# A change to a kernel

A Trainium2 kernel in raw Bass. Each change is traced through the code before it is run; then its result is given, and at the end why.

## The inputs

From the reference program:

~~~python
D_MODEL = 1024
BATCH = 1
SEQ = 256
DEPTH = 4
CTX_LEN = 256
GRID_W = 64
N_MIXERS = 3
WIDTH = D_MODEL
POOL_WINDOWS = (2, 4, 8, 16)
N_POOL_GROUPS = 4
POOL_GROUP = WIDTH // N_POOL_GROUPS
HEAD_DIM = 64
N_HEADS = WIDTH // HEAD_DIM
WIN_ROWS_MAX = 8
WIN_COLS = 16
CONV_WIDTH = 3
EPS = 1e-6
N_POOL_LAYERS = (DEPTH + 2) // 3
N_NA_LAYERS = (DEPTH + 1) // 3
N_CONV_LAYERS = DEPTH // 3
DEPTH_2 = 2
CHUNK = 64
D_HEAD = 64
QBLOCK = 128
ROPE_THETA = 10000.0
A_HEADS = 4
A_DV = 2 * D_HEAD
B_HEADS = 8
B_LOOKBACK = 8
B_BAND = (B_LOOKBACK + 1) * CHUNK
B_MAX_REL = 256
B_REL_SIZE = CHUNK + B_MAX_REL
C_HEADS = 4
C_DV = 2 * D_HEAD
N_BRANCH = 3
D_FF = 2816
A_QK = A_HEADS * 2 * D_HEAD
A_V = A_HEADS * A_DV
B_QKV = B_HEADS * D_HEAD
C_QK = C_HEADS * D_HEAD
C_V = C_HEADS * C_DV
SPLITS = (A_QK, A_QK, A_V, B_QKV, B_QKV, B_QKV, C_QK, C_QK, C_V, C_V, N_BRANCH * D_MODEL)
IN_COLS = sum(SPLITS)
_drawn_inputs = setup_inputs
def setup_inputs(seed=0):
    out = dict(first_inputs(seed))
    for name, value in second_inputs(seed + 1).items():
        if name != "x":
            out[name + "_2"] = value
    return out
def setup_inputs(seed=0):
    import zlib
    import numpy as np
    out = dict(_drawn_inputs(seed))
    spreads = {}
    factors = {'norm_g': 2.746,
     'na_rpb': 8.0,
     'conv_db': 8.0,
     'ffn1_norm_2': 3.905,
     'a_q_norm_2': 7.157,
     'a_k_norm_2': 6.998,
     'a_lambda_k1_2': 3.426,
     'a_subln_2': 13.165,
     'b_q_norm_2': 8.0,
     'b_k_norm_2': 8.0,
     'c_out_norm_2': 6.845,
     'ffn2_norm_2': 3.981,
     'b_rel_bias_2': 3.465}
    for name, (base, spread) in spreads.items():
        noise = np.random.default_rng([zlib.crc32(name.encode()), seed]).standard_normal(out[name].shape)
        drawn = base * np.exp(spread * noise) if base else spread * noise
        out[name] = __import__('jax').numpy.asarray(drawn.astype(out[name].dtype))
    for name, factor in factors.items():
        out[name] = (out[name] * factor).astype(out[name].dtype)
    return out
~~~

## The kernel

This version passes the check below. Parts that the changes do not touch are left out, as marked.

~~~python
from contextlib import ExitStack
import concourse.bass as bass
from concourse import mybir
F32 = mybir.dt.float32
F32R = mybir.dt.float32r
ALU = mybir.AluOpType
ACT = mybir.ActivationFunctionType
AX = mybir.AxisListType
P = 128
D = 1024
SEQ = 256
NT = SEQ // P
# ... lines 13 to 52 left out
NA_ROW = 7680
NA_ORDER = (0, 4, 5, 2, 3, 1, 6, 7)
NA_EARLY, NA_LATE = (0, 1), (2, 3)
NA_TURN_BANK = (6, 7, 3, 3)
NA_UNITS = 16
NA_SQUARED = (0, 2, 4, 6, 8, 10)
NA_Z_BANK = (3, 5, 6, 7)
NA_INV = 16
REL_PITCH = 3072
CV_ORDER = (2, 4, 3, 5, 0, 6, 1, 7)
CV_Z_BANK, CV_P_BANK = (4, 6, 4, 6), (6, 7, 6, 7)
CV_TAP_BANK = 5
MIX_ORDER = (1, 0, 4, 3, 2, 5, 6, 7, 8, 9, 10, 11, 12, 13, 14)
MIX_COPIED, MIX_SILU, MIX_ROPED = (4, 5, 7), 8, 6
MIX_TURNS = ((AK, 4), (AK + 256, 6), (AQ, 0), (AQ + 256, 2), (BK, 12), (BK + 256, 14), (BQ, 8), (BQ + 256, 10), (CK, 18), (CQ, 16))
MIX_TURN_AT = {13: (2, 3), 19: (6, 7), 31: (8, 9)}
MIX_UNITS, MIX_SOFT, MIX_FIRST = 10, 8, 16
MIX_B = 4
MAP_KEPT, MAP_PLACED = {4: 25, 5: 27, 6: 31, 7: 32}, {4: 26, 5: 28, 6: 32, 7: 33}
MIX_DELAYED = 6
MIX_Y = {1: (41, 4, 8, 12), 0: (45, 6, 0, 4), 2: (49, 4, 16, 20)}
MERGED_BANK = (0, 1, 4, 5)
MIX_SCRATCH, MIX_DECAY = GATES, GATES + 2560
MIX_STAT = (16, 0, 48, 32)
Y_STAT = 48
PLAN = [("p0_in", 16, 4), ("p0_grp", 2, 0), ("p0_out", 8, 2), ("na_in", 32, 8), ("na_out", 8, 2),
        ("cv_in", 32, 8), ("cv_out", 8, 2), ("p3_in", 16, 4), ("p3_grp", 2, 0), ("p3_out", 8, 2)]
for _l in range(LAYERS):
    PLAN += [(f"f1_in{_l}", 44, 11), (f"f1_down{_l}", 22, 2), (f"mix_in{_l}", 60, 15), (f"branch{_l}", 12, 6),
             (f"mix_out{_l}", 8, 2), (f"f2_in{_l}", 44, 11), (f"f2_down{_l}", 22, 2)]
G0, B0, GN = {}, {}, {}
_g = _b = 0
for _name, _ng, _nb in PLAN:
    G0[_name], B0[_name], GN[_name] = _g, _b, _ng
    _g, _b = _g + _ng, _b + _nb
GROUPS = _g
def conditions(a):
    return 2 if a < ADA_COLS + 4 else 1
def ada_of(stage, n):
    return {g - 4 * n: a for g, a in ADA_AT.get(stage, {}).items() if g // 4 == n}
class Signal:
    def __init__(self, sem, name, marks):
        self.sem, self.name, self.n, self.marks = sem, name, 0, marks
    def one(self, what):
        self.n += 1
        self.marks[self.name, what] = self.n
        return 1
    def count(self, what):
        return self.marks.get((self.name, what), 1)
def on(base, step, i):
    return base if i is None else i * step + base
def free(ap, dims, at=0):
    return bass.AP(ap.tensor, ap.offset + at, [list(ap.ap[0])] + [list(d) for d in dims])
def program(nc, I, out, marks):
# ... lines 107 to 113 stand in the diff
            return ctx.enter_context(nc.sbuf_tensor(name, shape, dt))
        def sem(name):
            return ctx.enter_context(nc.semaphore(name))
        raw = sb("raw", [P, SLOTS, SLOT])
        w_hi = sb("w_hi", [P, SLOTS, SLOT], F32R)
        w_lo = nc.alloc_sbuf_tensor_at("w_lo", [P, SLOTS, SLOT], F32R, offset=nc.lookup_mloc(raw).addr)
        act_rows = sb("act_rows", [P, 2 * KC + 24, SEQ])
        full = sb("full", [P, 2048])
        x_res = sb("x_res", [P, NT, D])
        proj = sb("proj", [P, NT * IN_COLS])
        bias = sb("bias", [P, 3072])
        pt = sb("pt", [P, 2048])
        ident = sb("ident", [P, P])
        diag_mask = sb("diag_mask", [P, 2 * P])
        na_mask = sb("na_mask", [P, SEQ])
        cols = sb("cols", [P, NCOL])
        mods = sb("mods", [P, DEPTH * 24, 2])
        gains = sb("gains", [P, DEPTH, 2, KC])
        cond = sb("cond", [P, KC, 32])
        pick = sb("pick", [P, 33])
        rope = sb("rope", [P, 2, NT, HD])
        head_gain = sb("head_gain", [P, 2, HD])
        mix_cols = sb("mix_cols", [P, 8])
        lam = sb("lam", [P, 8])
        stat = sb("stat", [P, 64])
        rstat = sb("rstat", [P, 64])
        gate_cols = sb("gate_cols", [P, 32])
        warm = sb("warm", [P, 16])
        eps = warm[:, 15:16]
        act_rows_r = nc.alloc_sbuf_tensor_at("act_rows_r", [P, 2 * KC + 24, SEQ], F32R, offset=nc.lookup_mloc(act_rows).addr)
        xt_hi, xt_lo = ([act_rows_r[:, (2 * s + low) * KC:(2 * s + low + 1) * KC, :] for s in range(2)] for low in range(2))
        qt, qk_hi = act_rows[:, 2 * KC:2 * KC + 24, :], act_rows_r[:, 2 * KC:2 * KC + 24, :]
        proj_r = nc.alloc_sbuf_tensor_at("proj_r", [P, NT * IN_COLS], F32R, offset=nc.lookup_mloc(proj).addr)
        ps = ctx.enter_context(nc.psum_tensor("ps", [P, 8, 512], F32))
        raw_in = [sem(f"raw_in{s}") for s in range(SLOTS)]
        ada_in = [[sem(f"ada_in{u}{k}") for k in range(4)] for u in range(2)]
        ada_used, ada_turned, ada_read = sem("ada_used"), sem("ada_turned"), sem("ada_read")
        ada_part, ada_totalled = sem("ada_part"), sem("ada_totalled")
        hi_done = sem("hi_done")
        lo_done = sem("lo_done")
        group_used = sem("group_used")
        acc_free = [sem("acc_free0"), sem("acc_free1")]
        param_in, x_in, ctx_in, const_in = sem("param_in"), sem("x_in"), sem("ctx_in"), sem("const_in")
        bias_in = [sem("bias_in0"), sem("bias_in1")]
        scratch_in, rel_in = sem("scratch_in"), sem("rel_in")
        gate_kept, gate_in = sem("gate_kept"), [sem("gate_in0"), sem("gate_in1")]
        bias_masked = sem("bias_masked")
        table_in = sem("table_in")
        final_gain_in = sem("final_gain_in")
        decay_in = sem("decay_in")
        na_kept, na_placed = sem("na_kept"), sem("na_placed")
        maps_kept, maps_in = ([sem(f"{n}{k}") for k in range(2)] for n in ("maps_kept", "maps_in"))
        out_done = sem("out_done")
        pe_done, act_done, dve_done = sem("pe_done"), sem("act_done"), sem("dve_done")
        pe_s, act_s, dve_s, part_s = (Signal(x, n, marks) for x, n in ((pe_done, "pe"), (act_done, "act"), (dve_done, "dve"), (ada_part, "part")))
# ... lines 169 to 174 left out
        def ada_slot(k, a):
            if ada_place(a):
                return proj[:, 8192 + k * 1024:8192 + (k + 1) * 1024]
            return (pt[:, 0:1024], pt[:, 1024:2048], bias[:, 2048:3072], free(proj[:, 0:1], [[1, 1024]], 14336))[k]
# ... lines 179 to 202 left out
        def na_out_bank(u):
            return 3 if u == NA_SQUARED[-1] else 2 if u < NA_UNITS - 3 else 4
        def na_due(i):
            return [u for u in range(NA_UNITS - 1) if u + (5 if u in NA_SQUARED else 3) == i]
        def na_last_of(k):
            return 4 * k + 2 if 4 * k + 2 in NA_SQUARED else 4 * k + 3
# ... lines 209 to 291 left out
        def _(sp):
            sent = [0]
            def send(src, dst_shape, i=None):
                g = sent[0]
                slot, prev = g % SLOTS, g - SLOTS
                if prev >= 0:
                    sp.wait_ge(group_used, on(prev + 1, 8, i))
                dst = free(raw[:, slot, 0:1], dst_shape)
                sp.dma_start(dst, src).then_inc(raw_in[slot], 16)
                sent[0] += 1
            def ada_weights(a, some=range(4)):
                v = I["ada_w"][ADA_ORDER[a] // ADA_COLS].rearrange("(c p) n -> p c n", p=P)
                for k in some:
                    before = a - 2 if a <= ADA_PAIRED else a - 1
                    if before >= 0:
                        sp.wait_ge(ada_used, 4 * before + k + 1)
                    n0 = (ADA_ORDER[a] % ADA_COLS) * 512
                    sp.dma_start(free(ada_slot(k, a), [[512, 2], [1, 512]]), v[:, 2 * k:2 * k + 2, n0:n0 + 512])\
                      .then_inc(ada_in[ada_place(a)][k], 16)
            def load_bias(hp):
                if hp >= 2:
                    sp.wait_ge(bias_masked, hp - 1)
                for h in range(2):
                    for rq in range(2):
                        src = bass.AP(na_rows.tensor, (2 * hp + h) * RPB_HEAD + (5 - rq) * RPB_C + 15, [[NA_ROW - 1, GRID_W], [1, RPB_SPAN]])
                        sp.dma_start(bias_windows(hp, [[1, RPB_SPAN]], h * 256, slice(64 * rq, 64 * rq + 64)), src).then_inc(bias_in[hp % 2], 16)
            def keep_map(l, i):
                sp.wait_ge(dve_done, dve_s.count(("map_t", l, i)))
                if maps_before(l, i):
                    sp.wait_ge(maps_in[i % 2], 64 * maps_before(l, i))
                sp.dma_start(map_rows[i % 2], map_squares(i, [[1, 768]])).then_inc(maps_kept[i % 2], 16)
            def place_map(l, i):
                sp.wait_ge(maps_kept[i % 2], 16 * (maps_before(l, i) + 1))
                sp.wait_ge(pe_done, pe_s.count(("ao", l, i - 2)))
                for kq in range(4):
                    src = bass.AP(map_rows.tensor, i % 2 * P * 768 + 192 * kq, [[768, 32], [32 * 768, 4], [1, 192]])
                    sp.dma_start(map_turned(i, [[192, 4], [1, 192]], 0, slice(32 * kq, 32 * kq + 32)), src).then_inc(maps_in[i % 2], 16)
            def narrow(w, blocks, nw, stage=None, prev=None, order=None, layer=None):
                v = w.rearrange("(c p) n -> p c n", p=P)
                def groups(n0, n, i=None):
                    for j in range(n * 4):
                        b = on(n0 + j // 4, 2, i)
                        c = (j % 4) * 2
                        send(v[:, c:c + 2, bass.ds(b * nw, nw)], [[nw, 2], [1, nw]], i)
                if stage:
                    for g in range(4 * blocks):
                        b, c = order[g // 4] if order else g // 4, (g % 4) * 2
                        send(v[:, c:c + 2, b * nw:(b + 1) * nw], [[nw, 2], [1, nw]])
                        if stage == "p0_in" and g == 1:
                            sp.dma_start(free(proj[:, 0:1], [[D, NT], [1, D]], CTX_RES),
# ... lines 342 to 344 left out
                        if g == 7 and prev:
                            for nb in range(2):
                                x_made(sp, prev, 1, nb)
                        if stage == "na_in" and g == 12:
                            sp.wait_ge(scratch_in, 16)
                            load_bias(0)
                            load_bias(1)
                        if stage == "na_in" and g == 16:
                            keep_gates(1)
                        for a in ada_sent(stage, g):
                            ada_weights(a)
                        if layer is not None:
                            for i in range(MIX_B, MIX_SOFT):
                                if g == SLOTS + MAP_PLACED[i]:
                                    place_map(layer, i)
                                if g == SLOTS + MAP_KEPT[i]:
                                    keep_map(layer, i)
                    return
                if blocks >= 4:
                    with sp.Fori(0, blocks // 2) as i:
                        groups(0, 2, i)
                    sent[0] += 8 * (blocks // 2 - 1)
                if blocks % 2:
                    groups(blocks - 1, 1)
            def wide(w, chunks):
                k = chunks // 8
                if k > 1:
                    with sp.Fori(0, k) as i:
                        for j in range(8):
                            send(w[bass.ds(i * 1024 + j * P, P), :], [[1, D]], i)
                    sent[0] += 8 * (k - 1)
                elif k:
                    for j in range(8):
                        send(w[j * P:(j + 1) * P, :], [[1, D]])
                for j in range(8 * k, chunks):
                    send(w[j * P:(j + 1) * P, :], [[1, D]])
            def send_table(dst, src):
                sp.dma_start(dst, src).then_inc(table_in, 16)
            def tables_of(l, part):
                if part == 0:
                    for k, name in enumerate(("a_q_norm_2", "a_k_norm_2")):
                        send_table(head_gain[:, k, :], bass.AP(I[name].tensor, l * HD, [[0, P], [1, HD]]))
                    for k, name in enumerate(("b_q_norm_2", "b_k_norm_2")):
                        for p in (0, HD):
                            send_table(mix_cols[p:p + HD, k:k + 1], bass.AP(I[name].tensor, l * HD, [[1, HD], [1, 1]]))
                if part == 1:
                    for h in range(4):
                        send_table(mix_cols[:, 2 + h:3 + h], bass.AP(I["c_out_norm_2"].tensor, l * 512 + h * P, [[1, P], [1, 1]]))
                    send_table(mix_cols[:, 6:7], bass.AP(I["a_subln_2"].tensor, l * 128, [[1, P], [1, 1]]))
                    sp.wait_ge(rel_in, 32 * (l + 1))
                    send_table(free(bias[:, 0:1], [[P, 8], [1, P]], 0), bass.AP(rel_rows.tensor, l * P * REL_PITCH + 256,
                                                                            [[REL_PITCH - 1, P], [REL_HEAD, 8], [1, P]]))
                if part == 2:
                    for k, name in enumerate(("a_lambda_q1_2", "a_lambda_k1_2", "a_lambda_q2_2", "a_lambda_k2_2")):
                        send_table(free(qt[:, 0:1, 0:1], [[1, HD]], 22 * SEQ + k * HD), bass.AP(I[name].tensor, l * HD, [[0, P], [1, HD]]))
                    send_table(free(bias[:, 0:1], [[SEQ, 8], [1, SEQ]], 1024), bass.AP(rel_rows.tensor, l * P * REL_PITCH + 128,
                                                                              [[REL_PITCH - 1, P], [REL_HEAD, 8], [1, SEQ]]))
            def keep_rel(l):
                for o, n in ((0, REL_ROW), (REL_ROW, REL_PITCH - REL_ROW)):
# ... lines 404 to 419 stand in the diff
                    sp.dma_start(bass.AP(gate_scratch.tensor, 2 * D * l + 32 * j, [[P, 2 * KC], [1, 32]]),
                                 gate_cols[32 * j + 16:32 * j + 32, :]).then_inc(gate_kept, 16)
            def gate_rows(l, slots, free_at):
                sp.wait_ge(gate_kept, gates_kept(l))
                sp.wait_ge(ada_used, free_at)
                for s, (where, o) in enumerate(slots):
                    sp.dma_start(free(where[:, 0:1], [[P, KC], [1, P]], o),
                                 bass.AP(gate_scratch.tensor, 2 * D * l + P * s, [[0, P], [2 * P, KC], [1, P]])).then_inc(gate_in[s], 16)
            def pool_weights(j, stage, prev=None):
                narrow(I["pool_w_in"][j], 4, 512, stage, prev, POOL_ORDER)
                keep_gates(3 * j)
                grp = I["pool_w_grp"][j].rearrange("g (c p) n -> p g c n", p=P)
                for h in range(2):
                    send(grp[:, 2 * h:2 * h + 2], [[512, 2], [256, 2], [1, 256]])
                wide(I["pool_w_out"][j], 8)
                gate_rows(3 * j, ((pt, 0), (pt, D))[:2 - j], 4 * max(ADA_AT[stage].values()) + 2)
            ada_weights(0)
            ada_weights(1, (0, 1))
            sp.wait_ge(param_in, 16 * PARAMS)
            ada_weights(1, (2, 3))
            pool_weights(0, "p0_in")
            narrow(I["na_w_in"][0], 8, 512, "na_in", "p0_out", NA_ORDER)
            for j in range(8):
                squared = 2 * j - 2 in NA_SQUARED
                if squared:
                    keep_squares(2 * j - 2)
                if j < 6:
                    load_bias(j + 2)
                send(I["na_w_out"][0][j * P:(j + 1) * P, :], [[1, D]])
                if squared:
                    place_squares(2 * j - 2)
            sp.wait_ge(na_kept, 16 * len(NA_SQUARED))
            gate_rows(1, ((bias, 2048),), 4 * max(ADA_AT["na_in"].values()) + 3)
            keep_gates(2)
            narrow(I["conv_w_in"][0], 8, 512, "cv_in", "na_out", CV_ORDER)
            wide(I["conv_w_out"][0], 8)
            gate_rows(2, ((pt, 0),), 4 * max(ADA_AT["cv_in"].values()) + 1)
            pool_weights(1, "p3_in", "cv_out")
            for l in range(LAYERS):
                def ffn_weights(gate, up, down, tables=False):
                    vg, vu = (w.rearrange("(c p) n -> p c n", p=P) for w in (gate, up))
                    for pair in range(FF_PAIRS):
                        for v in (vg, vu):
                            for c in range(0, KC, 2):
                                send(v[:, c:c + 2, pair * 512:(pair + 1) * 512], [[512, 2], [1, 512]])
                        if tables and pair == 0:
                            keep_rel(l)
                        if tables and pair < 3:
                            tables_of(l, pair)
                    for c in range(0, KC, 4):
                        for v in (vg, vu):
                            send(v[:, c:c + 4, FF_PAIRS * 512:FF], [[FF_REST, 4], [1, FF_REST]])
                    wide(down, FF // P)
                ffn_weights(I["ffn1_w_gate_2"][l], I["ffn1_w_up_2"][l], I["ffn1_w_down_2"][l], tables=True)
                narrow(I["w_in_2"][l], 15, 512, f"mix_in{l}", order=MIX_ORDER, layer=l)
# ... lines 475 to 482 left out
            for t, nb in ((0, 0), (0, 1), (1, 0)):
                half = slice(nb * 512, (nb + 1) * 512)
                x_made(sp, last_sum, t, nb)
                sp.dma_start(tile_rows[:, t, half], x_res[:, t, half]).then_inc(out_done, 16)
            quarter = slice(512, 768)
            sp.wait_ge(dve_done, dve_s.count(("last_quarter", 0)))
            sp.dma_start(tile_rows[:, 1, quarter], x_res[:, 1, quarter]).then_inc(out_done, 16)
            sp.wait_ge(out_done, 80)
        @block.gpsimd
        def _(pool):
# ... lines 493 to 497 left out
            def masked(hp):
# ... lines 499 to 501 left out
                for t in range(NT):
                    last = pool.tensor_tensor(free(bias[:, 0:1], [[512, 2], [GRID_W, 4], [1, GRID_W]], (hp % 2) * 1024 + t * SEQ),
# ... lines 504 to 523 left out
        def _(act):
# ... lines 525 to 538 left out
            for name, r, n in (("c", 0, 8), ("c_ctx", 8, 8), ("ffn1_norm_2", C_FFN1, 16), ("mix_norm_2", C_MIX, 16),
                               ("ffn2_norm_2", C_FFN2, 16), ("pool_scale", C_PSCALE, 16), ("conv_dw", C_DW, 24),
                               ("conv_db", C_DB, 8)):
                load(proj[r:r + n, 0:P], bass.AP(I[name].tensor, 0, [[P, n], [1, P]]), param_in)
            load(proj[0:96, P:2 * P], bass.AP(I["ada_b"].tensor, 0, [[P, 96], [1, P]]), param_in)
            load(proj[96:128, P:2 * P], bass.AP(I["norm_g"].tensor, 0, [[P, 32], [1, P]]), param_in)
# ... lines 545 to 549 left out
            def rms(key, t, src):
# ... lines 551 to 553 left out
                act.activation(rstat[:, t:t + 1], stat[:, t:t + 1], ACT.Sqrt, bias=eps[:],
# ... lines 555 to 557 left out
            def rms_halves(key, prev, t, ahead=0, some=(0, 1)):
# ... lines 559 to 568 left out
                act.activation(rstat[:, t:t + 1], stat[:, 2 * t + 1:2 * t + 2], ACT.Sqrt, bias=stat[:, 8 + t:9 + t],
# ... lines 570 to 576 left out
            def gained(key, t, u, l):
                n = KC // units_of(t)
                act.wait_ge(pe_done, pe_s.count(("tp", key, t, u)))
                for f in range(u * n, (u + 1) * n):
                    v = ps[:, turn_bank(key, t, u), (f % n) * P:(f % n + 1) * P]
                    last = act.activation(v, v, ACT.Identity, scale=gains[:, l, t // 2, f:f + 1],
                                          bias=mods[:, 24 * l + f, t // 2:t // 2 + 1])
# ... lines 584 to 635 left out
            def pool_layer(name, j, streams):
# ... lines 637 to 663 left out
                for n in range(3):
                    if streams == 1 and n == 0:
                        split(1)
                        load(free(bias[:, 0:1], [[1, 2048]]), I["bands"], table_in)
                        load(free(qt[:, 0:1, 0:1], [[1, D]]), bass.AP(I["final_g"].tensor, 0, [[0, P], [1, D]]), final_gain_in)
# ... lines 669 to 671 left out
                    if n == 2:
                        if streams > 1:
                            load(na_rows[:, 0:NA_HEADS * RPB_HEAD], bass.AP(I["na_rpb"].tensor, 0, [[0, GRID_W], [1, NA_HEADS * RPB_HEAD]]),
# ... lines 675 to 701 left out
                    for f in range(8):
                        high_of_z(f)
                split(4)
            def na_high(k):
                act.wait_ge(pe_done, pe_s.count(("tp", "naq", 0, k)))
                act.activation(qk_hi[:, 2 * k:2 * k + 2, :], ps[:, NA_TURN_BANK[k], :].rearrange("p (c n) -> p c n", c=2),
                               ACT.Copy, scale=0.125).then_inc(act_done, act_s.one(("qk_hi", "na", k)))
            def na_keys_high(n):
                act.wait_ge(group_used, G0["na_in"] + 4 * n + 4)
                for hp in range(4 * n - 12, 4 * n - 8):
                    act.activation(keys_high(hp), ps[:, keys_bank(hp), :].rearrange("p (s n) -> p s n", s=2),
                                   ACT.Copy).then_inc(act_done, act_s.one(("keys", hp)))
            def na_z_high(k):
                act.wait_ge(dve_done, dve_s.count(("na_z", k)))
                act.wait_ge(group_used, end_of("na_in") + 1)
                act.activation(xt_hi[0][:, 2 * k:2 * k + 2, :], ps[:, NA_Z_BANK[k], :].rearrange("p (c n) -> p c n", c=2),
                               ACT.Copy).then_inc(act_done, act_s.one(("xhi", "naz", 0, k)))
            def na_gate(n):
                g = G0["na_in"] + 4 * n
                act.wait_ge(group_used, g + 4)
                act.activation(pj(3 * D + (n - 6) * 512, 512, NA_COLS), ps[:, 0:2, :], ACT.Tanh,
                               scale=0.5).then_inc(act_done, act_s.one(("na_tanh", n)))
            def na_layer():
                for n in range(3):
                    split(4)
                split(2)
                na_keys_high(3)
                split(2)
                na_keys_high(4)
                split(4)
                na_high(0)
                na_high(1)
                for i in range(NA_UNITS + 2):
                    if i < NA_UNITS:
                        act.wait_ge(pe_done, pe_s.count(("na_s", i)))
                        if i - 3 in NA_SQUARED:
                            act.wait_ge(dve_done, dve_s.count(("na_sq", i - 3)))
                        elif i >= 3:
                            act.wait_ge(pe_done, pe_s.count(("na_t", i - 3, 1)))
                        act.activation(na_rows_of(i, [[512, 2], [1, 256]], 256), ps[:, 4:6, 256:512],
                                       ACT.Copy).then_inc(act_done, act_s.one(("na_c", i)))
                    if 1 <= i <= NA_UNITS:
                        u = i - 1
                        act.wait_ge(dve_done, dve_s.count(("na_m", u)))
                        for c in range(2):
                            e = na_rows_of(u, [[1, 512]], c * 512)
                            m, r = (u % 4) * 2 + c, 8 + (u % 4) * 2 + c
                            act.activation(e, e, ACT.Exp, bias=stat[:, m:m + 1],
                                           accum_out=stat[:, r:r + 1]).then_inc(act_done, act_s.one(("na_e", u, c)))
                    if i in (7, 15):
                        na_gate(6 + i // 8)
                    if i == NA_UNITS:
                        na_z_high(0)
                    if i >= 2:
# ... lines 756 to 762 stand in the diff
                        if i == NA_UNITS:
                            na_z_high(1)
                        if i % 2 == 0:
                            split(1)
                    if 1 <= i <= len(NA_LATE):
                        na_high(NA_LATE[i - 1])
                split(3)
                act.wait_ge(dve_done, dve_s.count(("na_half", 3)))
                act.wait_ge(acc_free[(B0["na_in"] + 7) % 2], reads(B0["na_in"] + 7))
                for t in range(NT):
                    for h in range(4):
                        v = pj(4 * D - SEQ + h * HD, HD, NA_COLS, t=t)
                        r = NA_INV + 24 + 4 * t + h
                        last = act.activation(v, v, ACT.Copy, scale=rstat[:, r:r + 1])
                last.then_inc(act_done, act_s.one(("na_g", 3)))
                split(1)
                na_z_high(2)
                na_z_high(3)
            def conv_layer():
                g, b = G0["cv_in"], B0["cv_in"]
                def high_of_p(k):
                    act.wait_ge(dve_done, dve_s.count(("full", "cvp", 0, k)))
                    act.activation(xt_hi[1][:, 2 * k:2 * k + 2, :], ps[:, CV_P_BANK[k], :].rearrange("p (c n) -> p c n", c=2),
                                   ACT.Copy).then_inc(act_done, act_s.one(("xhi", "cvp", 0, k)))
                for n in range(8):
                    split(4)
                    if n == 7:
                        high_of_p(0)
                        high_of_p(1)
                        split(2)
                    if n in (5, 7):
                        act.wait_ge(group_used, g + 4 * n + 3 + 1)
                        act.activation(pj(CV_ORDER[n] * 512, 512, NA_COLS), ps[:, 2 * ((b + n) % 2):2 * ((b + n) % 2) + 2, :],
                                       ACT.Silu).then_inc(acc_free[(b + n) % 2], 1)
                split(1)
                high_of_p(2)
                high_of_p(3)
                split(1)
            def ffn(name, l):
                stage = f"{name}_in{l}"
                g, b = G0[stage], B0[stage]
                late = (name, l) == ("f1", 0)
                def pair(n, i=None, ahead=0):
                    split(4 - ahead, i)
                    act.wait_ge(group_used, on(g + 8 * n + 3 + 1, 8, i))
                    rows = pj(0, FF, FF)[:, :, bass.ds(on(n * 512, 512, i), 512)]
                    if late:
                        for t in range(NT):
                            last = act.activation(rows[:, t], ps[:, 2 * (b % 2) + t, :], ACT.Silu, scale=rstat[:, t:t + 1])
                    else:
                        last = act.activation(rows, ps[:, 2 * (b % 2):2 * (b % 2) + 2, :], ACT.Silu)
                    last.then_inc(acc_free[b % 2], 1)
                    split(4, i)
                key = f"{name}h{l}"
# ... lines 817 to 846 left out
            def mix(l):
# ... lines 848 to 857 left out
                def root(n):
                    act.wait_ge(dve_done, dve_s.count(("hss", l, n)))
                    c = MIX_STAT[n]
                    act.activation(rstat[:, c:c + 16], stat[:, c:c + 16], ACT.Sqrt, bias=eps[:],
# ... lines 862 to 870 left out
                def exponents(i):
                    act.wait_ge(dve_done, dve_s.count(("am", l, i)))
                    for c in range(2):
                        for t in range(NT):
                            e = mix_rows_of(i, [[1, (t + 1) * P]], c, t * P)
                            k = (i % 4) * 4 + c * 2 + t
                            act.activation(e, e, ACT.Exp, bias=stat[:, k:k + 1],
# ... lines 878 to 902 left out
                for G in range(60):
# ... lines 904 to 935 left out
                    if G == 41:
                        act.wait_ge(dve_done, dve_s.count(("ya_ss", l)))
                        act.wait_ge(dve_done, dve_s.count(("yc_ss", l)))
                        act.activation(rstat[:, Y_STAT:Y_STAT + 16], stat[:, Y_STAT:Y_STAT + 16], ACT.Sqrt, bias=eps[:],
# ... lines 940 to 972 left out
            load(free(bias[:, 0:1], [[1, 2048]]), I["bands"], const_in)
# ... lines 974 to 993 left out
            def both_roots(t):
                act.wait_ge(act_done, act_s.count(("fin_xg", t, 1)))
                act.wait_ge(dve_done, dve_s.count(("fin_b", t)))
                act.activation(rstat[:, t:t + 1], stat[:, 5 + 2 * t:6 + 2 * t], ACT.Sqrt, bias=stat[:, 12 + t:13 + t],
# ... lines 998 to 1031 left out
        def _(pe):
# ... lines 1033 to 1263 left out
            def pool_layer(name, l, streams):
# ... lines 1265 to 1268 left out
                def pooled(k):
                    for s in range(streams):
                        bank = pooled_bank(streams, k, s)
                        read_out(bank)
                        for c in range(2):
                            for t in range(NT):
                                lo, hi = ((0, P + POOL_REACH), (P - POOL_REACH, SEQ))[t]
                                last = pe.matmul(ps[:, bank, c * SEQ + lo:c * SEQ + hi],
                                                 free(proj[:, 0:1], [[1, P]], POOL_TOKENS + (2 * s + t) * 512 + (2 * k + c - 4) * P),
                                                 free(bias[:, 0:1], [[1, hi - lo]], k * 512 + t * SEQ + lo), start=t == 0, stop=t == 1,
# ... lines 1279 to 1364 left out
            def na_values(u):
                if u in NA_SQUARED:
                    pe.wait_ge(na_placed, 64 * (u // 2 + 1))
# ... lines 1368 to 1372 left out
                for k in range(4):
                    for c in range(2):
# ... lines 1375 to 1380 left out
                        maps = na_placed_rows([[256, 4], [1, 32]], 32 * (4 * c + k)) if u in NA_SQUARED else pt[:, o:o + P]
# ... lines 1382 to 1384 left out
            def na_layer():
# ... lines 1386 to 1435 left out
                for i in range(NA_UNITS + 2):
# ... lines 1437 to 1450 left out
                    if i >= 2 and i - 2 not in NA_SQUARED:
# ... lines 1452 to 1696 left out
        def _(dve):
# ... lines 1698 to 1848 left out
            def gated_sum(stage, key, t, nb):
# ... lines 1850 to 1853 left out
                rows, o = (bias, 2048) if key == "na" else (pt, (t // 2) * D)
# ... lines 1855 to 1967 left out
                    for s in range(streams):
                        to = free(proj[:, 0:1], [[1, 1024]], (0 if n else POOL_TOKENS) + s * 1024)
                        last = dve.tensor_copy(to, pair_of(b + n, s))
                    last.then_inc(acc_free[(b + n) % 2], 1)
                if streams > 1:
                    ada_sums(name + "_in", 3, 2 * streams, lambda: pooled_low(0))
                else:
                    pooled_low(0)
                pooled_low(1)
                pooled_low(2)
                ada_turns(name + "_in", 3, 2 * streams)
                pooled_low(3)
                if streams > 1:
                    for f in range(8):
                        z_made(f)
                        if f:
                            z_low(f - 1)
                    z_low(7)
                else:
                    z_made(1)
                    for f in (3, 5, 7):
                        z_made(f)
                        z_low(f - 3)
                        z_low(f - 2)
                    z_low(6)
                    z_low(7)
            def na_layer():
                g, b = G0["na_in"], B0["na_in"]
                for n in range(6):
                    ada_beside("na_in", n, 4)
                    if n == 5:
                        for k in NA_EARLY:
                            low_of_qk("na", k)
                    if n in (3, 4):
                        for hp in range(4 * n - 12, 4 * n - 8):
                            dve.wait_ge(act_done, act_s.count(("keys", hp)))
                            last = dve.tensor_tensor(keys_low(hp), ps[:, keys_bank(hp), :].rearrange("p (s n) -> p s n", s=2),
                                                     keys_high(hp).bitcast(F32), ALU.subtract)
                    else:
                        dve.wait_ge(group_used, g + 4 * n + 3 + 1)
                        last = dve.tensor_copy(pj(NA_ORDER[n] * 512, 512, NA_COLS), pair_of(b + n))
                    if n in (1, 2):
                        last = dve.tensor_copy(pj((n + 1) * 512, 512, 2048, at=NA_CTX), pair_of(b + n, 1))
                    last.then_inc(acc_free[(b + n) % 2], 1)
                def values(u):
                    dve.wait_ge(pe_done, pe_s.count(("na_out", u)))
                    dve.tensor_copy(pj((u // 4) * SEQ + (u % 2) * P, P, NA_COLS, t=(u // 2) % 2),
                                    ps[:, na_out_bank(u), 0:P]).then_inc(dve_done, dve_s.one(("na_o", u)))
                def turned(u):
                    if u in NA_SQUARED:
                        dve.wait_ge(act_done, act_s.count(("na_e", u, 1)))
                        if u:
                            dve.wait_ge(na_kept, 16 * (u // 2))
                        dve.transpose(free(bias[:, 0:1], [[32, 8], [256, 4], [1, 32]], 2048),
# ... lines 2022 to 2028 stand in the diff
                    at = NA_INV + u // 4 * 8 + u % 2 * 4 + u // 2 % 2 * 2
                    dve.reciprocal(rstat[:, at:at + 2], stat[:, 8 + (u % 4) * 2:10 + (u % 4) * 2]).then_inc(dve_done, dve_s.one(("na_r", u)))
                    if u == NA_UNITS - 1:
                        dve.wait_ge(dve_done, dve_s.count(("na_r", u)))
                        r = rstat[:, NA_INV + 24:NA_INV + 32]
                        dve.tensor_scalar(r, r, 0.5, None, ALU.mult).then_inc(dve_done, dve_s.one(("na_half", 3)))
                def gate_made(n):
                    v = pj(3 * D + (n - 6) * 512, 512, NA_COLS)
                    dve.wait_ge(act_done, act_s.count(("na_tanh", n)))
                    dve.scalar_tensor_tensor(out=v, in0=v, scalar=1.0, in1=ps[:, 0:2, :], op0=ALU.add,
                                             op1=ALU.mult).then_inc(acc_free[(b + n) % 2], 1)
                def gate_scaled(k):
                    n = 6 + k // 2
                    dve.wait_ge(acc_free[(b + n) % 2], reads(b + n))
                    dve.wait_ge(dve_done, dve_s.count(("na_r", 4 * k + 3)))
                    for t in range(NT):
                        o = 3 * D + k * SEQ + t * NA_COLS
                        gate = free(proj[:, 0:1], [[HD, 4], [1, HD]], o)
                        last = dve.scalar_tensor_tensor(out=gate, in0=gate, scalar=0.5,
                                                        in1=free(rstat[:, 0:1], [[1, 4], [0, HD]], NA_INV + 8 * k + 4 * t),
                                                        op0=ALU.mult, op1=ALU.mult)
                    last.then_inc(dve_done, dve_s.one(("na_g", k)))
                def gated(k):
                    dve.wait_ge(pe_done, pe_s.count(("tp", "nag", 0, k)))
                    dve.wait_ge(dve_done, dve_s.count(("na_o", na_last_of(k))))
                    z = ps[:, NA_Z_BANK[k], :].rearrange("p (c n) -> p c n", c=2)
                    dve.tensor_tensor(z, z, pj(k * SEQ, SEQ, NA_COLS), ALU.mult).then_inc(dve_done, dve_s.one(("na_z", k)))
                def z_low(k):
                    dve.wait_ge(act_done, act_s.count(("xhi", "naz", 0, k)))
                    dve.tensor_tensor(xt_lo[0][:, 2 * k:2 * k + 2, :], ps[:, NA_Z_BANK[k], :].rearrange("p (c n) -> p c n", c=2),
                                      xt_hi[0][:, 2 * k:2 * k + 2, :].bitcast(F32), ALU.subtract)\
                       .then_inc(dve_done, dve_s.one(("xt", "naz", 0, k)))
                for i in range(NA_UNITS + 2):
                    if i < NA_UNITS:
                        dve.wait_ge(bias_masked, i // 2 + 1)
# ... lines 2064 to 2074 stand in the diff
                        gate_scaled((i - 10) // 2)
                    if i == NA_UNITS:
                        gated(0)
                    due = na_due(i)
                    for u in due[:-1]:
                        values(u)
                    if i >= 2:
                        turned(i - 2)
                    if i == NA_UNITS:
                        gate_made(7)
                    for u in due[-1:]:
                        values(u)
                    if i == NA_UNITS // 2 - 1:
                        gate_made(6)
                    if i == NA_UNITS:
                        z_low(0)
                        gated(1)
                        z_low(1)
                    if 1 <= i <= len(NA_LATE):
                        low_of_qk("na", NA_LATE[i - 1])
                gate_scaled(2)
                values(NA_UNITS - 1)
                gated(2)
                gated(3)
                z_low(2)
                z_low(3)
            def conv_layer():
                g, b = G0["cv_in"], B0["cv_in"]
                def rows_of(n):
                    return pj(CV_ORDER[n] * 512, 512, NA_COLS)
                def copied(n):
                    dve.wait_ge(group_used, g + 4 * n + 3 + 1)
                    dve.tensor_copy(rows_of(n), pair_of(b + n)).then_inc(acc_free[(b + n) % 2], 1)
                def z_made(n):
                    dve.wait_ge(group_used, g + 4 * n + 3 + 1)
                    dve.wait_ge(acc_free[(b + n - 1) % 2], reads(b + n - 1))
                    dve.tensor_tensor(rows_of(n - 1), rows_of(n - 1), pair_of(b + n), ALU.mult).then_inc(acc_free[(b + n) % 2], 1)
                def z_turned(h, some):
                    dve.wait_ge(acc_free[(b + 2 * h + 1) % 2], reads(b + 2 * h + 1))
                    last = squares_turned(
                        lambda q, n: free(proj[32 * q:32 * q + 32, 0:1], [[ZT_ROW, 4], [P, NT], [1, 32]], ZT + 4 * h * ZT_ROW + 1 + n),
                        lambda i, n: free(proj[32 * i:32 * i + 32, 0:1], [[P, 4], [NA_COLS, NT], [1, 32]], D + h * 512 + n), some)
                    if 3 in some:
                        last.then_inc(dve_done, dve_s.one(("zt", h)))
                def taps(k):
                    dve.wait_ge(dve_done, dve_s.count(("zt", k // 2)))
                    if k == 0:
                        dve.wait_ge(ada_read, ada_of("cv_in", 3)[1] + 1)
                    for tap in (1, 0, 2):
                        for f in (2 * k, 2 * k + 1):
                            acc = ps[:, CV_TAP_BANK, (f % 2) * SEQ:(f % 2 + 1) * SEQ]
                            z = free(proj[:, 0:1], [[1, SEQ]], ZT + f * ZT_ROW + tap)
                            w = cols[:, C_DW + 8 * tap + f:C_DW + 8 * tap + f + 1]
                            if tap == 1:
                                last = dve.tensor_scalar(acc, z, w, cols[:, C_DB + f:C_DB + f + 1], ALU.mult, ALU.add)
# ... lines 2130 to 2222 left out
            def mix_tables(l, j):
# ... lines 2224 to 2235 left out
                if j in (4, 5):
                    o, n = ((0, P), (1024 + P, SEQ))[j - 4]
                    m = free(bias[:, 0:1], [[n, 8], [1, P]], o)
# ... lines 2239 to 2246 left out
            def mix(l):
# ... lines 2248 to 2305 left out
                def logits(i):
# ... lines 2307 to 2311 left out
                    for c in range(2):
# ... lines 2313 to 2316 left out
                        for t in range(NT):
# ... lines 2318 to 2320 left out
                            else:
                                mask = bias[:, t * 1024 + h * n:t * 1024 + (h + 1) * n]
# ... lines 2323 to 2594 left out
def kernel(**inputs):
# ... lines 2596 to 2602 left out
    for _ in range(2):
        nc = bacc.Bacc("TRN2", target_bir_lowering=False, num_devices=1)
        aps = {n: nc.dram_tensor(f"in_{n}", a.shape, mybir.dt.from_np(a.dtype), kind="ExternalInput").ap() for n, a in arrays.items()}
        out = nc.dram_tensor("out_0", (1, SEQ, D), F32, kind="ExternalOutput").ap()
# ... lines 2607 to 2609 left out
~~~

## The check

Each version is built for the chip and then run in the instruction-level simulator with its race detector on. The run must end, and the outputs must be finite and agree with the reference within bounds. A version can fail by a data race, a semaphore race, a deadlock, NaN or inf, wrong values, a read of memory that it has not written, or a refusal by the build. The simulator fills memory that was never written with NaN and refuses most reads of bytes that still belong to an earlier tile.

## Change 1, to the kernel above

~~~diff
--- before.py
+++ after.py
@@ -107,7 +107,7 @@
     na_rows = nc.dram_tensor("na_rows", (GRID_W, NA_ROW), F32, kind="Internal").ap()
     rel_rows = nc.dram_tensor("rel_rows", (LAYERS, P, REL_PITCH), F32, kind="Internal").ap()
     map_rows = nc.dram_tensor("map_rows", (2, P, 768), F32, kind="Internal").ap()
-    na_squares = nc.dram_tensor("na_squares", (P, 1024), F32, kind="Internal").ap()
+    na_squares = nc.dram_tensor("na_squares", (2, P, 1024), F32, kind="Internal").ap()
     gate_scratch = nc.dram_tensor("gate_scratch", (DEPTH, KC, 2, P), F32, kind="Internal").ap()
     with ExitStack() as ctx:
         def sb(name, shape, dt=F32):
@@ -404,16 +404,16 @@
                     sp.dma_start(rel_rows[l, :, o:o + n], bass.AP(I["rel"].tensor, l * REL_ROW, [[0, P], [1, n]])).then_inc(rel_in, 16)
             def keep_squares(u):
                 sp.wait_ge(dve_done, dve_s.count(("na_sq", u)))
-                if u:
-                    sp.wait_ge(na_placed, 64 * (u // 2))
-                sp.dma_start(na_squares[:], bias[:, 2048:3072]).then_inc(na_kept, 16)
+                if u >= 4:
+                    sp.wait_ge(na_placed, 64 * (u // 2 - 1))
+                sp.dma_start(na_squares[u // 2 % 2], bias[:, 2048:3072]).then_inc(na_kept, 16)
             def place_squares(u):
                 sp.wait_ge(na_kept, 16 * (u // 2 + 1))
                 if u:
                     sp.wait_ge(pe_done, pe_s.count(("na_out", u - 2)))
                 for kq in range(4):
                     sp.dma_start(na_placed_rows([[256, 4], [1, 256]], 0, slice(32 * kq, 32 * kq + 32)),
-                                 bass.AP(na_squares.tensor, 256 * kq, [[1024, 32], [32 * 1024, 4], [1, 256]])).then_inc(na_placed, 16)
+                                 bass.AP(na_squares.tensor, u // 2 % 2 * P * 1024 + 256 * kq, [[1024, 32], [32 * 1024, 4], [1, 256]])).then_inc(na_placed, 16)
             def keep_gates(l):
                 sp.wait_ge(dve_done, dve_s.count(("gate_cols", l)))
                 for j in range(4):
@@ -756,7 +756,7 @@
                         u = i - 2
                         if u not in NA_SQUARED:
                             act.wait_ge(pe_done, pe_s.count(("na_t", u, 1)))
-                            if u >= 2:
+                            if u >= 2 and u - 2 not in NA_SQUARED:
                                 act.wait_ge(pe_done, pe_s.count(("na_out", u - 2)))
                             act.activation(pt[:, (u % 2) * 1024 + 512:(u % 2) * 1024 + 1024], ps[:, 7, :],
                                            ACT.Copy).then_inc(act_done, act_s.one(("na_pt", u, 1)))
@@ -2022,7 +2022,7 @@
                                       na_rows_of(u, [[P, 8], [32, 4], [1, 32]])).then_inc(dve_done, dve_s.one(("na_sq", u)))
                     else:
                         dve.wait_ge(pe_done, pe_s.count(("na_t", u, 0)))
-                        if u >= 2:
+                        if u >= 2 and u - 2 not in NA_SQUARED:
                             dve.wait_ge(pe_done, pe_s.count(("na_out", u - 2)))
                         dve.tensor_copy(pt[:, (u % 2) * 1024:(u % 2) * 1024 + 512], ps[:, 6, :]).then_inc(dve_done, dve_s.one(("na_pt", u, 0)))
                     dve.wait_ge(act_done, act_s.count(("na_e", u, 1)))
@@ -2064,11 +2064,11 @@
                         dve.wait_ge(pe_done, pe_s.count(("na_s", i)))
                         if i >= 3 and i - 3 not in NA_SQUARED:
                             dve.wait_ge(pe_done, pe_s.count(("na_t", i - 3, 1)))
-                        dve.wait_ge(act_done, act_s.count(("na_c", i)))
                         dve.tensor_tensor(na_rows_of(i, [[512, 2], [1, SEQ]]), ps[:, 4:6, 0:SEQ],
                                           free(bias[:, 0:1], [[512, 2], [1, SEQ]], ((i // 2) % 2) * 1024 + (i % 2) * SEQ),
                                           ALU.add).then_inc(dve_done, dve_s.one(("na_l", i)))
                         dve.wait_ge(dve_done, dve_s.count(("na_l", i)))
+                        dve.wait_ge(act_done, act_s.count(("na_c", i)))
                         dve.reduce_max(stat[:, (i % 4) * 2:(i % 4) * 2 + 2], na_rows_of(i, [[512, 2], [1, 512]]),
                                        AX.X, negate=True).then_inc(dve_done, dve_s.one(("na_m", i)))
                     if i in (10, 12):
~~~

### Trace

1. The hunks in order:
   - `na_squares` grows from (P, 1024) to (2, P, 1024), DRAM scratch.
   - `keep_squares` and `place_squares`: DRAM slot `u // 2 % 2`; the `na_placed` wait changes from 64*(u//2) for u≥2 to 64*(u//2-1) for u≥4.
   - ACT, before copying bank 7 to `pt`: the `na_out` wait of u-2 is dropped when u-2 is squared.
   - DVE, before copying bank 6 to `pt`: the same drop.
   - DVE, in the logits step: the wait on `na_c` moves from before the `tensor_tensor` that reads `ps[:, 4:6, 0:SEQ]` to before `reduce_max`.

2. DRAM indices. A slot is 128*1024 = 131072 elements. The largest read of `place_squares` in slot 1 is 131072 + 768 + 31*1024 + 3*32768 + 255 = 262143, the last element of 262144. Squared units 0, 2, 4, 6, 8, 10 use slots 0, 1, 0, 1, 0, 1, and keep and place use the same expression. Each place still waits `na_kept` for 16*(u//2+1), so it reads bytes that its own keep has landed.

3. Does keep(4) overwrite slot 0 while place(0) still reads it? SP issues keep(0), place(0), keep(2), place(2), keep(4). keep(4) waits `na_placed` ≥ 64, which is place(0)'s four DMAs of 16. But place(2) has been issued by then, and the Trainium skill's DMA page warns that two DMAs in flight on one semaphore can fill each other's count. Could increments of place(2) meet the 64? place(2) is issued only after `sp.wait_ge(pe_done, pe_s.count(("na_out", u - 2)))`, that is na_out(0). Before unit 0's values, PE executes `pe.wait_ge(na_placed, 64 * (u // 2 + 1))` = 64, when only place(0) is outstanding. So all 64 of place(0) are in before place(2) starts. In the middle, keep(6) waits 128, and place(4) followed na_out(2), which waited 128. At the end keep(10) waits 256, and place(8) followed na_out(6), which waited 256. The count is unambiguous and the slot is free.

4. Other users of the same bytes. DVE's transpose into `bias` at 2048 for u waits `na_kept` ≥ 16*(u//2), so the preceding keep has read it; keep(u) itself waits `na_sq` of u. The placed rows are rewritten by place(u) only after na_out(u-2). keep(2) and keep(0) write different slots. Waits were only weakened on SP, and no new wait can close a cycle there.

5. `pt` reuse. Slot u%2 is written only for unsquared u: 1, 3, 5, 7, 9, 11, 12, 13, 14, 15. For odd u, u-2 is never squared, so the wait stays. For u = 12, u-2 = 10 is squared and the wait goes, on both engines. Unit 10 reads maps from `na_placed_rows`, by `maps = na_placed_rows(...) if u in NA_SQUARED else pt[...]`, so no attention unit has used slot 0 before 12. For u = 14, u-2 = 12 is unsquared and the wait stays. Slot 0 is also ada slot 0; where its last load falls is decided by lines left out. Nothing printed makes u = 12 a conflict.

6. The moved wait: SBUF first. DVE writes `na_rows_of(i, [[512, 2], [1, SEQ]])`, columns 0-255 of each half; ACT's `na_c` writes columns 256-511. These are disjoint. The reduction reads all 512 and now waits both `na_l` and `na_c`, so it reads complete data. For reuse of the row: with i-3 unsquared, DVE waits `na_t` of (i-3, 1). With i-3 squared, such as i = 3, the old `na_c` wait carried `na_sq` through ACT; now the transpose of unit 0 and the new write have only DVE queue order, the transpose having been issued in trip 2. This is a write after a read on one engine, and it comes only at i = 3, so it does not look like the first trouble.

7. The moved wait: PSUM. At i = 0 both engines are released by `na_s` of 0. ACT runs `act.activation(na_rows_of(i, ...), ps[:, 4:6, 256:512], ACT.Copy)`, reading banks 4 and 5 on all partitions. DVE, after `bias_masked` and `na_s`, runs `dve.tensor_tensor(..., ps[:, 4:6, 0:SEQ], ...)`, reading banks 4 and 5 on the same partitions. The columns differ, the banks do not: each bank holds 512 fp32. Previously DVE waited `na_c` of i between the two. Does any remaining line order them?
   - `bias_masked` ≥ 1 comes from the pool engine and does not follow `na_c`.
   - ACT's printed waits before `na_c` are `na_s(i)` and, from i = 3, `na_sq(i-3)` or `na_t(i-3, 1)`. None is `na_l(i)`.
   - `dve.wait_ge(act_done, ... ("na_c", i))` now stands after the read.

   So the two reads are unordered in every trip 0 to 15. In a middle trip, i = 7, both wait `na_s(7)`, ACT also `na_sq(4)`, DVE no unit-4 semaphore; again nothing joins them. At i = 15 the shape is the same.

8. Is a read against a read a fault? The Trainium skill's PSUM page states that ScalarE read with VectorE read on one bank and quadrant raises `PSUM_COLLISION`, even at disjoint columns, and that colliding reads return wrong data. The kernel's neighbours fit this: the turned maps of unsquared units are split as bank 6 for DVE and bank 7 for ACT, and `gate_made` waits `na_tanh` before DVE touches banks 0 and 1. The old `na_c` wait kept banks 4 and 5 apart.

9. Consequence for PE. Formerly `na_l(i)` implied that ACT had read banks 4 and 5; now only `na_m(i)` does. Which mark PE waits for before writing unit i+1's scores is in lines left out, so a PE write against ACT's read cannot be settled either way.

10. Weighing. Double-buffered squares hold through PE's `na_placed` wait, and the `pt` relaxation concerns only u = 12 and looks sound in the printed lines. The moved `na_c` wait leaves ACT and DVE reading banks 4 and 5 together from the first unit, both released by the same `na_s`. No deadlock or index fault appears. The forecast is a PSUM bank conflict reported as a data race at the first attention unit; the remaining doubt is whether the detector counts two reads.

Verdict before the run: it fails with a data race (chance of passing: 33 in 100).

### Result

The version failed with a data race.

~~~text
PsumBankConflict: PSUM bank conflict (core 0): Activation READ(ps) and the earlier DVE READ(ps) both use PSUM bank 4, partitions 0-31, and nothing orders them: the earlier instruction is DVE instruction #330 and engine Activation is only synchronized with DVE instructions through #327.
Prior Instruction I-14039 : DVE TensorTensor wait:S[pe_done]>=45 out=[dt.float32@full_set:[[2048, 128], [512, 2], [1, 256]]] in=[dt.float32@ps_set+2048:[[4096, 128], [512, 2], [1, 256]], dt.float32@bias_set:[[3072, 128], [512, 2], [1, 256]]] op=AluOpType.add  update:S[dve_done]++1
Current Instruction I-2507 : ACT Activation wait:S[pe_done]>=45 out=[dt.float32@full_set+256:[[2048, 128], [512, 2], [1, 256]]] in=[dt.float32@ps_set+2304:[[4096, 128], [512, 2], [1, 256]], 0, 1, 0] func=ActivationFunctionType.Copy  update:S[act_done]++1
~~~

## Trying a fix

Step 7 found it: `DVE TensorTensor` (#330) and `ACT Activation` both read PSUM bank 4, partitions 0-31, after `pe_done` >= 45; Activation is synchronized only through DVE #327. A repair must put the `na_c` wait back before the `tensor_tensor`; it then covers `reduce_max` too.

~~~diff
--- before.py
+++ after.py
@@ -2065,9 +2065,9 @@
                         if i >= 3 and i - 3 not in NA_SQUARED:
                             dve.wait_ge(pe_done, pe_s.count(("na_t", i - 3, 1)))
+                        dve.wait_ge(act_done, act_s.count(("na_c", i)))
                         dve.tensor_tensor(na_rows_of(i, [[512, 2], [1, SEQ]]), ps[:, 4:6, 0:SEQ],
                                           free(bias[:, 0:1], [[512, 2], [1, SEQ]], ((i // 2) % 2) * 1024 + (i % 2) * SEQ),
                                           ALU.add).then_inc(dve_done, dve_s.one(("na_l", i)))
                         dve.wait_ge(dve_done, dve_s.count(("na_l", i)))
-                        dve.wait_ge(act_done, act_s.count(("na_c", i)))
                         dve.reduce_max(stat[:, (i % 4) * 2:(i % 4) * 2 + 2], na_rows_of(i, [[512, 2], [1, 512]]),
                                        AX.X, negate=True).then_inc(dve_done, dve_s.one(("na_m", i)))
~~~

With the wait in front, DVE reads banks 4 and 5 only after ACT has finished its copy, in every trip, and `na_l` again implies that copy. The wait stood there before the change, so it adds no cycle. What remains is hidden risk in the kept parts: the two DRAM slots, whose counts hold by the PE wait on `na_placed`, and the dropped `na_out` wait at unit 12, where left-out users of `pt` are likely much earlier. A pass is expected. Chance of passing: 90 in 100.

The patched version passed the check.

The run confirms that with the `na_c` wait back before the `tensor_tensor` the whole version passes; it was not run on a chip. The patch cures the fault. The try says that a repair must put this wait back, which is too strict: a wait by ACT for `na_l` of i before its copy would also order these two reads, with PE waiting for `na_m` of i before it writes the next scores and, where i-3 is squared, DVE waiting for `na_sq` of i-3 before its write, though no run tried it. The patch gives up the overlap of ACT's copy with DVE's add, which is the whole of that hunk. The DRAM slots and the relaxed `pt` waits pass with it, but no run tested either alone. For `pt` at unit 12 the forecast guessed at left-out lines.

## Why change 1 failed

The rule that decides the case is the one in step 8, from the Trainium skill's PSUM page: two engines may not use one bank and quadrant at once, and two reads count. Before the change the `na_c` wait in front of the `tensor_tensor` kept DVE out of banks 4 and 5 until ACT had copied its columns.

A chip would be harmed if the reads overlap in time: the page reports a collision error, with wrong data for the readers. Whether they overlap on a chip was not run.

The trace in hindsight. The forecast was right. Step 7 decided it and holds, and step 8, which also holds, supplied the rule that two reads count. The message confirms that rule, which settles the doubt in step 10.

Step 5 left ada slot 0 to lines left out, and step 9 left PE's mark open. The patched version keeps the other edits of the change, and together they pass in the simulator. Step 9's doubt falls away there, since `na_l` again follows `na_c`. So does step 6's reliance on DVE queue order for i = 3: `na_c` is again waited before the write, and ACT waits `na_sq` of unit 0 before that copy.

To carry over. When a wait is moved past an instruction that reads or writes PSUM, check by bank and quadrant, not by column, whether it was the only order between two engines; unordered accesses by two engines to one bank and quadrant conflict, even when both only read.
